# A change to a kernel

A Trainium2 kernel in raw Bass. Each change is traced through the code before it is run; then its result is given, and at the end why.

## The inputs

From the reference program:

~~~python
D_MODEL = 1024
BATCH = 1
SEQ = 256
DEPTH = 1
CONV_A_WIDTH = 512
CONV_A_K = 3
DN_HEADS = 8
DN_DK = 128
DN_DV = 128
DN_CONV_K = 5
CHUNK = 64
DN_QK = DN_HEADS * DN_DK
DN_VW = DN_HEADS * DN_DV
N_BRANCH = 2
D_FF = 2816
N_MOD = 9
EPS = 1e-6
SPLIT_SIZES = (
    CONV_A_WIDTH,
    CONV_A_WIDTH,
    CONV_A_WIDTH,
    2 * DN_QK + DN_VW,
    DN_VW,
    4 * DN_HEADS,
    N_BRANCH * D_MODEL,
)
IN_COLS = sum(SPLIT_SIZES)
SPLIT_OFFSETS = tuple(int(v) for v in np.cumsum(SPLIT_SIZES)[:-1])
DEPTH_2 = 2
N_MIXERS = 2
N_ATTN_LAYERS = (DEPTH_2 + 1) // 2
N_MLSTM_LAYERS = DEPTH_2 // 2
DA_HEADS = 8
DA_HEAD_DIM = 64
DA_V_DIM = 2 * DA_HEAD_DIM
DA_PROJ = 3 * DA_HEADS * 2 * DA_HEAD_DIM
Q_BLOCK = 128
REL_BUCKETS = 32
REL_MAX_DIST = 128
ML_HEADS = 4
ML_V_DIM = D_MODEL // ML_HEADS
ML_QK_DIM = ML_V_DIM // 2
ML_CHUNK = 64
CONV_WIDTH = 4
ML_QK_WIDTH = 2 * ML_HEADS * ML_QK_DIM
ML_V_WIDTH = ML_HEADS * ML_V_DIM
D_FF_2 = 4 * D_MODEL
_drawn_inputs = setup_inputs
def setup_inputs(seed=0):
    out = dict(first_inputs(seed))
    for name, value in second_inputs(seed + 1).items():
        if name != "x":
            out[name + "_2"] = value
    return out
def setup_inputs(seed=0):
    import zlib
    import numpy as np
    out = dict(_drawn_inputs(seed))
    spreads = {}
    factors = {'norm_ffn1': 4.169,
     'dn_norm': 8.0,
     'norm_ffn2': 7.014,
     'attn_lambda_q1_2': 8.0,
     'mlstm_norm_2': 2.844,
     'mlstm_b_i_2': 64.0,
     'mlstm_conv_b_2': 33.446,
     'mlstm_head_norm_2': 3.848}
    for name, (base, spread) in spreads.items():
        noise = np.random.default_rng([zlib.crc32(name.encode()), seed]).standard_normal(out[name].shape)
        drawn = base * np.exp(spread * noise) if base else spread * noise
        out[name] = __import__('jax').numpy.asarray(drawn.astype(out[name].dtype))
    for name, factor in factors.items():
        out[name] = (out[name] * factor).astype(out[name].dtype)
    return out
~~~

## The kernel

This version passes the check below. Parts that the changes do not touch are left out, as marked.

~~~python
from contextlib import ExitStack
import concourse.bass as bass
import numpy as np
from concourse import mybir
F32 = mybir.dt.float32
F32R = mybir.dt.float32r
ALU = mybir.AluOpType
ACT = mybir.ActivationFunctionType
AX = mybir.AxisListType
P = 128
S = 256
D = 1024
# ... lines 13 to 19 left out
CH = 64
HG = 4
# ... lines 22 to 40 left out
    same = (half[:, None] == half[None, :])
# ... lines 42 to 60 left out
    at, cols = {}, 0
    for k, v in parts.items():
        at[k] = (cols, v.shape[1])
# ... lines 64 to 78 left out
    after = np.where(k[None, :] >= q[:, None], 0.0, NEG)
# ... lines 80 to 83 left out
    at, cols = {}, 0
    for n, v in parts.items():
        at[n] = (cols, v.shape[1])
# ... lines 87 to 90 left out
        self.engine, self.sem, self.n = engine, sem, 0
# ... lines 92 to 97 left out
        self.engine, self.sem, self.n = engine, sem, {}
# ... lines 99 to 101 left out
class Plan:
    def __init__(self):
        self.slab, self.slabs, self.loads, self.sums, self.key = {}, [], [], {}, []
        self.uses, self.due = [0, 0, 0, 0], []
        self.shared, self.seen = {}, {0: 0, 1: 0, 10: 0}
    def weight(self, key, w, k0, nk, col, wide=False):
# ... lines 108 to 110 left out
        self.slabs.append((w, k0, nk, col, wide))
# ... lines 112 to 127 left out
        self.sums[key] = (b, self.uses[at] if at else self.uses[0] // 2)
# ... lines 129 to 140 left out
    def bank(self, *key):
        return self.sums[key]
def make_plan(A):
# ... lines 144 to 154 left out
    def columns(name, w, n, col=0):
# ... lines 156 to 218 left out
    for part in range(2):
        for j in range(2):
            plan.weight(("ao", part, j), A["attn_w_out_2"][0], 4 * part, 4, 2 * j * SLAB, True)
            plan.group("ao", part, j, 0)
            plan.group("ao", part, j, 1)
# ... lines 224 to 262 left out
def build(nc, A, out):
# ... lines 264 to 272 left out
    with ctx:
# ... lines 274 to 333 left out
        ktm = at("ktm", [P, 2, HG, P], F32, dl)
        vtm = at("vtm", [P, 2, HG, P], F32, dl + 4 * KB)
        decb = at("decb", [P, 4, HG, CH], F32, dl + 8 * KB)
        dec = at("dec", [P, 4, HG, CH], F32, dl + 12 * KB)
        st = at("st", [P, 2, HG, P], F32, dl + 8 * KB)
        bmat = at("bmat", [P, 4, HG, CH], F32, dl + 16 * KB)
        tmpc = at("tmpc", [P, 4, HG, CH], F32, dl + 20 * KB)
        oacc = at("oacc", [P, 2, HG, P], F32, dl + 20 * KB)
# ... lines 342 to 344 left out
        rr = at("rr", [P, HG, P], F32, dl + 24 * KB)
        vn = at("vn", [P, HG, P], F32, dl + 26 * KB)
# ... lines 347 to 349 left out
        vns = at("vns", [P, HG, P], F32, dl + 32 * KB)
        t3 = at("t3", [P, HG, P], F32, dl + 36 * KB)
        t1 = at("t1", [P, HG, P], F32, dl + 38 * KB)
        zs = [at("zs0", [P, HG, S], F32, dl + 40 * KB), at("zs1", [P, HG, S], F32, 92 * KB)]
        attm = at("attm", [P, 4, HG, CH], F32, 88 * KB)
# ... lines 355 to 390 left out
        nsq = at("nsq", [P, 2, S], F32, big + 55 * KB)
        ytm = [at(f"ytm{i}", [P, 2, S], F32, big + (57 + 2 * i) * KB) for i in range(2)]
        def row_at(p):
            return arow[4 if p == 13 else p % 2 + (2 if p in (14, 15) else 0)]
        def cs2(name):
            a, n = C2_at[name]
            return cst2[:, a - 384:a - 384 + n]
# ... lines 398 to 403 stand in the diff
        def s(name):
            if name not in SEM:
                SEM[name] = ctx.enter_context(nc.semaphore(name))
            return SEM[name]
        raw_loaded = [s(f"raw_loaded{r}") for r in range(SLOTS)]
        bank_free = {b: s(f"bank_free{b}") for b in (0, 1, 5, 6, 10, 13)}
# ... lines 410 to 415 left out
        TB, TX, TAB, TE, TG, TGN, TBN, TGS, TEG, TED, TES = range(11)
        TRK = TG
# ... lines 418 to 421 left out
        def pslice(ap, p):
            return ap[:, p * P:(p + 1) * P]
        def chunk(ap, c):
            o = (0, 2, 3, 1)[c] * CH
            return ap[:, o:o + CH]
        PAIR = [0, 1, 1, 0]
# ... lines 428 to 433 stand in the diff
            i = load_of[what]
            e.wait_ge(raw_loaded[i % SLOTS], 16 * (i // SLOTS) + 16)
            return i % SLOTS
        def raw_half(n, h):
            w, k0, nk, col, wide = plan.slabs[n]
            r = load_of[("weight", n)] % SLOTS
            if wide:
# ... lines 441 to 447 left out
        def low_ready(n, h):
            if h:
                return s("lo_ready1"), sum(raw_half(m, 1)[1] for m in range(n + 1))
            if by_pool(n):
                return s("lo_ready_pool"), by_gpsimd.index(n) + 1
            return s("lo_ready0"), by_vector.index(n) + 1
# ... lines 454 to 468 left out
        def _(sp):
            def load(i):
                kind, n = plan.loads[i]
                r = i % SLOTS
                if i >= SLOTS:
                    before, m = plan.loads[i - SLOTS]
                    if before == "ada":
                        p, a = divmod(m, 2)
                        if p in BY_VECTOR:
                            sp.wait_ge(s("row_sums"), 2 * BY_VECTOR.index(p) + a + 1)
                        else:
                            sp.wait_ge(s("ada_sums"), 2 * BY_TENSOR.index(p) + a + 1)
# ... lines 481 to 489 left out
                w, k0, nk, col, wide = plan.slabs[n]
                w = w.rearrange("(k p) n -> p k n", p=P)
                if wide:
# ... lines 493 to 496 left out
            for i in range(len(plan.loads)):
# ... lines 498 to 505 left out
                if 17 <= i < 21:
                    j, n = i - 17, ("a_log_fwd", "a_log_bwd", "dt_bias_fwd", "dt_bias_bwd")[i - 17]
                    sp.dma_start(abc[:, j, :], A[n].broadcast_to([P, HD])).then_inc(s("abc_in"), 16)
                if 21 <= i < 25:
                    j, n = i - 21, ("q1", "q2", "k1", "k2")[i - 21]
                    sp.dma_start(lamv[:, j, :], A[f"attn_lambda_{n}_2"].broadcast_to([P, 64])).then_inc(s("small_in"), 16)
# ... lines 512 to 519 left out
            for t in range(2):
                sp.wait_ge(s(f"y_ready{t}"), 2)
                cols = slice(t * 512, t * 512 + 512)
# ... lines 523 to 527 left out
        def _(pool):
            pool.memset(cpad, 0.0).then_inc(s("cpad_zero"), 1)
            for n in range(LAST + 1):
# ... lines 531 to 537 left out
                if plan.key[n][0] == "aqkv" and 4 <= AQKV.index(plan.key[n][1]) < 8:
                    if AQKV.index(plan.key[n][1]) == 4:
                        pool.wait_ge(s("first_rstd"), 1)
                    c = AQKV.index(plan.key[n][1]) - 4
# ... lines 542 to 548 left out
        def _(pe):
# ... lines 550 to 564 left out
            def mod_sums(p):
                if p in BY_VECTOR:
                    pe.wait_ge(s("row_sums"), 2 * BY_VECTOR.index(p) + 2)
# ... lines 568 to 575 left out
            def half(n, h, b, hl, first, last, ready=None, between={}):
                w, k0, nk, col, wide = plan.slabs[n]
                i = (2 * n + h) % HALVES
                sem, count = low_ready(n, h)
                ks = range(0, 4) if wide else kparts(nk)[h]
# ... lines 581 to 611 left out
            def u_ready(norm):
                return s("u_ready"), 8 * SPLIT.index(norm), 1
# ... lines 614 to 623 left out
            def squares(norm, tiles=(0, 1, 6, 7)):
                v = NORMS.index(norm)
# ... lines 626 to 744 left out
            def mixer():
# ... lines 746 to 768 left out
                follow.next("d_dp")
                columns("wb", 4, U, (s("yb_ready"), 0, 4))
                columns("wo", 4, (lambda k: mg_hl[:, k]), (s("mg_ready"), 0, 2), then="ffn2", pair=16)
            def gates():
                pe.wait_ge(s("wba_in"), 16)
                pe.wait_ge(s("uf_full"), 1)
                for p in range(2):
                    for side, rows in enumerate(SIDES):
# ... lines 777 to 794 left out
            def delta(hh, fill):
                H = [hh * HG + h for h in range(HG)]
                idn = cs("ident")
                if hh:
                    follow.next("d_dp")
                pe.wait_ge(s("silu_done"), 4 + 6 * hh)
                for p in range(2):
                    for h in range(HG):
                        for side in range(2):
# ... lines 804 to 806 left out
                            pe.matmul(bank(6)[SIDES[side], o:o + CH], kc, kc, start=True, stop=True)
                            mm = pe.matmul(bank(7)[SIDES[side], o:o + CH], kc, chunk(qkv[:, H[h], :], c),
# ... lines 809 to 817 left out
                follow.next("d_ap")
# ... lines 819 to 827 left out
                def over(rows, n):
                    return rows if n < 2 else SIDES[1 - SIDES.index(rows)]
                def pieces(b, left, right, into, out_of):
                    for q in range(2):
                        for h in range(HG):
                            for rows in SIDES:
                                for j in range(2):
# ... lines 835 to 839 left out
                                    if q == 1 and h == HG - 1 and rows == SIDES[1]:
# ... lines 841 to 843 left out
                follow.next("d_dp")
                for _ in range(2):
                    follow.next("d_ap")
                pieces(4, pcs, unit, stay, stay)
                fill("a5")
                follow.next("d_ap")
                pe.wait_ge(s("silu_done"), 6 + 6 * hh)
                turned(2, 2 * HD)
                follow.next("d_dp")
                for j in range(2):
                    follow.next("d_ap")
                for level in range(5):
                    if level:
                        for j in range(2):
                            follow.next("d_dp")
                    pieces(4, bmat, unit, over, stay)
                    if not level:
                        follow.next("d_dp")
                    pieces(6, amat, lambda rows, n, h: bmat[rows, n, h, :], over, stay)
                    fill(f"p{level}")
                    for j in range(2):
                        follow.next("d_ap")
                        follow.next("d_dp")
                    pieces(2, tmat, lambda rows, n, h: pcs[rows, n, h, :], stay, over)
                    fill(f"l{level}")
                for j in range(2):
                    follow.next("d_dp")
                for n in range(4):
                    p = PAIR[n]
                    fill(f"s{n}a")
                    if n:
                        for b, base in ((2, HD), (3, 0)):
                            follow.next("d_dp")
                            for h in range(HG):
                                for d in range(2):
                                    side = side_of(n, d)
                                    c = 3 - p if side else p
                                    mm = pe.matmul(bank(b)[SIDES[side], h * P:(h + 1) * P],
                                                   chunk(qkv[:, base + H[h], :], c), st[:, d, h, :],
                                                   start=True, stop=True)
# ... lines 884 to 908 stand in the diff
                    spread(1)
                fill("e")
                for p in range(2):
                    follow.next("d_dp")
                    for h in range(HG):
                        mm = pe.transpose(bank(2 + p)[:, h * P:(h + 1) * P], oacc[:, p, h, :], idn)
                    mm.then_inc(s("d_pd"), 1)
            def attention():
# ... lines 917 to 919 left out
                def scores(h):
# ... lines 921 to 923 left out
                    for blk, (o, n) in enumerate(((256, 128), (0, 256))):
                        for m in range(2):
                            r = slice(64 * m, 64 * m + 64)
# ... lines 927 to 959 left out
                def out_turned(part):
                    pe.wait_ge(s("a_on"), part + 1)
                    for h in range(4):
                        for t in range(2):
                            mm = pe.transpose(bank(OUT_BANKS[part][h // 2])[:, (h % 2) * S + t * P:(h % 2) * S + (t + 1) * P],
                                              otm[:, t, 4 * part + h, :], cs("ident"))
# ... lines 966 to 1023 left out
                for part in range(2):
                    for c in range(4):
                        b = open_bank("ao", part, c // 2, c % 2)
                        half(plan.slab[("ao", part, c // 2)], c % 2, b, lambda k: a_hl[k // 4][:, k % 4], True, True,
                             (s("a_ready"), 0, 2))
                        if part == 0:
# ... lines 1030 to 1155 left out
        def _(act):
            chain = Chain(act, s("act_order"))
            link = chain.link
            def split_hi(n, h):
# ... lines 1160 to 1167 left out
                act.copy(w_hi[t % HALVES][:, 0:k, :], src).then_inc(hi_ready, 1)
# ... lines 1169 to 1173 left out
            def low_out(key):
                b, before = plan.bank(*key)
                filled(key)
                for m in range(2):
                    op = act.copy(lowp[b != 10][:, m, :], two(b - 10 + m)[:, 1, :])
                op.then_inc(s(f"low_out{b}"), 1)
            def row_out(p):
                b, before = plan.bank("ada", p)
                act.wait_ge(s("ada_sums"), 2 * BY_TENSOR.index(p) + 2)
                if turn(p) >= 2:
                    act.wait_ge(s("mod_sums"), turn(p) - 1)
                act.copy(row_at(p), bank(b)).then_inc(bank_free[b], 1)
            def table(f):
                act.activation(act_mark, cc[:, 1:2], f)
            def norm(name):
                v = NORMS.index(name)
# ... lines 1190 to 1200 left out
            def shifted(name):
                first = 8 * SPLIT.index(name)
# ... lines 1203 to 1213 left out
            def fresh(name, key, c):
# ... lines 1215 to 1222 left out
                sl = slice(2 * c, 2 * c + 2)
# ... lines 1224 to 1229 left out
            def ffn(name, norm_name, then):
# ... lines 1231 to 1236 left out
                def mid(i):
                    act.wait_ge(s("mid_f"), MID[name] + i + 1)
                    act.copy(mid_hi[:, 2 * i:2 * i + 2, :], mt).then_inc(s("mid_hi_ready"), 1)
# ... lines 1240 to 1262 left out
            def evict(key, dst, f=None):
                b, _ = plan.bank(*key)
                filled(key)
                op = act.copy(dst, two(b)) if f is None else act.activation(dst, two(b), f)
# ... lines 1267 to 1301 left out
            link(act.copy(brow, bank(6)[0:8, 0:384]))
# ... lines 1303 to 1313 left out
            def take(kind, key, after):
                if kind == "qkv":
# ... lines 1316 to 1322 left out
                    act.copy(pad[n % 2][:, :, 2:2 + S], two(b))
# ... lines 1324 to 1329 left out
                elif kind == "b":
                    b, before = plan.bank(kind, key)
                    act.wait_ge(bank_free[b], before + 1)
                    sl = slice(2 * key, 2 * key + 2)
                    act.copy(ya_hl[:, sl, 0, :], yaf[:, sl, :]).then_inc(s("ya_hi_ready"), 1)
# ... lines 1335 to 1368 left out
            def mixer():
# ... lines 1370 to 1373 left out
                for i in range(HEADSTART):
                    next(pieces)
                    if i == 0:
                        act.wait_ge(s("u_ready"), 8 * SPLIT.index("mix") + 8)
# ... lines 1378 to 1382 left out
                    if i == 9:
                        act.wait_ge(s("brow_out"), 16)
                        act.dma_start(bias_dram, bias_row.broadcast_to([P, 8 * 384])).then_inc(s("bias_copies"), 16)
                    if i == 2:
                        row_out(13)
                    if i == 3:
                        act.wait_ge(s("ba_ps"), 1)
                        act.activation(tk(TB).rearrange("p (a b) -> p a b", a=2),
# ... lines 1391 to 1399 left out
                    if i == 7:
                        act.wait_ge(s("g_ps"), 1)
                        act.copy(tk(TGS), bank(4)[:, 0:32]).then_inc(s("gs_ready"), 1)
# ... lines 1403 to 1406 left out
                        act.activation(tk(TED), tk(TED), ACT.Exp).then_inc(s("eg_ready"), 1)
# ... lines 1408 to 1418 left out
                for j in range(4):
                    ahead(plan.slab[("wb", j)])
                    act.wait_ge(s("mg_f"), j + 1)
                    act.copy(mg_hi[:, 2 * j:2 * j + 2, :], yao[j // 2][:, 2 * (j % 2):2 * (j % 2) + 2, :])\
# ... lines 1423 to 1430 left out
            def heads_hi(c):
                act.copy(u_hi[:, 4 * c:4 * c + 4, :], qkv[:, 4 * c:4 * c + 4, :]).then_inc(s("yb_hi_ready"), 1)
            def delta(hh, fill):
                def b4(i):
                    return bank(i).rearrange("p (h c) -> p h c", h=HG)
                flat = lambda x: x.rearrange("q n h c -> q (n h c)")
                act.wait_ge(s("silu_done"), 4 + 6 * hh)
# ... lines 1438 to 1444 stand in the diff
                act.wait_ge(s("ssk_ready"), hh + 1)
                act.activation(tk(TE)[:, 0:8], tk(TX)[:, 16:24], ACT.Sqrt).then_inc(s("d_ad"), 1)
                fill("a1b")
                fill("a2")
                for j in range(2):
                    follow.next("d_pa")
                    act.copy(flat(amat[:, 2 * j:2 * j + 2]), bank(4 + j)).then_inc(s("d_ap"), 1)
                fill("a5")
                for p in range(2):
                    follow.next("d_pa")
                    op = act.copy(vtm[:, p, :, :], b4(2 + p))
                op.then_inc(s("d_ad"), 1)
                for level in range(5):
                    for j in range(2):
                        follow.next("d_pa")
                        act.copy(flat(tmat[:, 2 * j:2 * j + 2]), bank(4 + j)).then_inc(s("d_ap"), 1)
                    fill(f"p{level}")
                    fill(f"l{level}")
                for n in range(4):
                    fill(f"s{n}a")
                    if n:
                        follow.next("d_pa")
                        for h in range(HG):
                            e = tk(TEG).rearrange("q (n h) -> q n h", n=4)[:, n, hh * HG + h:hh * HG + h + 1]
                            op = act.activation(t3[:, h, :], bank(3)[:, h * P:(h + 1) * P], ACT.Copy, scale=e)
# ... lines 1470 to 1476 stand in the diff
                    heads_hi(0)
                fill("e0")
                follow.next("d_da")
                act.activation(tk(TE, 8), tk(TX, 8), ACT.Sqrt, bias=cc[:, 0:1], scale=1.0 / P).then_inc(s("d_ad"), 1)
                fill("e")
                if hh == 0:
# ... lines 1483 to 1489 left out
            def mlp(name, norm_name, then):
                first = MID[name]
                def mid(j):
                    act.wait_ge(s("mid_f"), first + j + 1)
                    act.copy(mid_hi[:, 2 * j:2 * j + 2, :], (mt, mt2)[j % 2]).then_inc(s("mid_hi_ready"), 1)
# ... lines 1495 to 1507 left out
            def attention():
# ... lines 1509 to 1518 left out
                def values(g):
                    act.wait_ge(s("a_vT"), g + 1)
                    act.copy(vt2[:, :, 2 * g:2 * g + 2, :], bank(4).rearrange("p (t h c) -> p t h c", t=2, h=2))\
                        .then_inc(s("a_v"), 1)
                def turned(h):
# ... lines 1524 to 1526 left out
                    act.copy(aT[h % 4], bank(6)[:, 0:384]).then_inc(s("a_aT"), 1)
# ... lines 1528 to 1537 left out
                def roots(part):
                    act.wait_ge(s("a_o"), 4 * part + 4)
                    r = stat[:, 16:32].rearrange("p (t h) -> p t h", t=2)[:, :, 4 * part:4 * part + 4]
                    act.activation(r, r, ACT.Sqrt, bias=cc[:, 0:1], scale=1.0 / P).then_inc(s("a_rms"), 1)
                def high(part):
                    for b in range(2):
                        act.wait_ge(s("a_oT"), 2 * part + b + 1)
                        act.activation(a_hl[part][:, 2 * b:2 * b + 2, 0, :], two(OUT_BANKS[part][b]), ACT.Copy, scale=lam[:, 6:7])\
                            .then_inc(s("a_uhi"), 1)
                act.wait_ge(s("bias_copies"), 16)
                for part, o, n in ((tz[:, :, 0:S], P - 1, S), (tz[:, :, S:S + P], 2 * P - 1, P)):
                    act.dma_start(part, bass.AP(tensor=bias_dram.tensor, offset=o,
# ... lines 1550 to 1553 left out
                act.wait_ge(s("ss_ready"), NORMS.index("attn") + 1)
# ... lines 1555 to 1610 left out
            def mlstm():
# ... lines 1612 to 1619 left out
                def values(h):
                    act.wait_ge(s("m_vT"), h + 1)
                    act.copy(vt3[:, :, 2 * h:2 * h + 2, :], bank(7).rearrange("p (t m c) -> p t m c", t=2, m=2))\
# ... lines 1623 to 1646 left out
                def high(h):
                    act.wait_ge(s("m_uf"), h + 1)
                    act.copy(m_hl[0][:, 2 * h:2 * h + 2, :], uf[:, 2 * h:2 * h + 2, :]).then_inc(s("m_uhi"), 1)
# ... lines 1650 to 1663 left out
                act.copy(acol, bank(3)[:, 384:400].rearrange("p (t h) -> p t h", t=2)).then_inc(s("m_acol_in"), 1)
# ... lines 1665 to 1713 left out
        def _(dve):
            chain = Chain(dve, s("dve_order"))
            link = chain.link
            mul, add, sub = ALU.mult, ALU.add, ALU.subtract
# ... lines 1718 to 1731 left out
            def mod_out(p):
                b, before = plan.bank("mod", p)
                dve.wait_ge(s("mod_sums"), turn(p) + 1)
                dve.tensor_tensor(modc[:, 4 * p:4 * p + 4], bank(b)[:, 0:4], prm[:, B_ADA + 4 * p:B_ADA + 4 * p + 4], add)\
                    .then_inc(bank_free[b], 1)
                dve.wait_ge(bank_free[b], before + 1)
            def rows(p, a):
                done = 2 * BY_VECTOR.index(p) + a
# ... lines 1740 to 1745 left out
                for k in range(4):
                    x, c = raw4[r][:, k, :], cpad[:, 4 * a + k, 0:1]
                    op = (dve.scalar_tensor_tensor(row, x, c, row, mul, add) if a or k else
# ... lines 1749 to 1754 left out
            def square(c):
                sl = slice(2 * c, 2 * c + 2)
                dve.tensor_tensor(uf[:, sl, :], hT[:, sl, :], hT[:, sl, :], mul).then_inc(s("sq_ready"), 1)
            def summed(name, c):
                if c == 0 or c == 3 and name not in LATE[:-1]:
                    return
                dve.wait_ge(s("sq_ready"), 4 * NORMS.index(name) + c + 1)
                op = dve.tensor_tensor(uf[:, 0:2, :], uf[:, 0:2, :], uf[:, 2 * c:2 * c + 2, :], add)
# ... lines 1763 to 1775 left out
            def root(name):
                dve.wait_ge(s("rms_ready"), [n for n in NORMS if not n.startswith("mlp")].index(name) + 1)
                link(dve.reciprocal(rstd, rms))
            def low(name, c):
                dve.wait_ge(s("u_hi_ready"), 8 * SPLIT.index(name) + 2 * c + 2)
# ... lines 1781 to 1786 left out
            def shifted_low(name, k):
                dve.wait_ge(s("u_hi_ready"), 8 * SPLIT.index(name) + k + 1)
                dve.scalar_tensor_tensor(u_lo[:, k, :], uf[:, k, :], mod_at(MODS[name])[:, k:k + 1],
                                         u_hi[:, k, :].bitcast(F32), add, sub).then_inc(s("u_ready"), 1)
# ... lines 1791 to 1836 left out
            def ffn(name, norm_name, gate, then):
# ... lines 1838 to 1845 left out
                def mid_low(i):
                    dve.wait_ge(s("mid_hi_ready"), MID[name] + i + 1)
                    sl = slice(2 * i, 2 * i + 2)
# ... lines 1849 to 1909 left out
            def take(kind, key, low):
# ... lines 1911 to 1923 left out
                elif kind == "v":
# ... lines 1925 to 1927 left out
                    sl = slice(2 * key, 2 * key + 2)
# ... lines 1929 to 1943 left out
            def conv(n, m):
                k = 8 * (n % 6 // 2) + HG * (n // 6) + 2 * (n % 2) + m
                y = cacc[n % 2][:, m, :]
                for t in (0, 1, 3, 4):
                    w = prm[:, CONV_DN + 24 * t + k:CONV_DN + 24 * t + k + 1]
                    x = pad[n % 2][:, m, t:t + S]
                    op = dve.scalar_tensor_tensor(y, x, w, y, mul, add)
# ... lines 1951 to 1954 left out
            def conv_a(t):
                for m in range(4):
                    w = prm[:, CONV_A + 4 * t + m:CONV_A + 4 * t + m + 1]
                    x = cv[:, m, t:t + S]
                    op = (dve.tensor_scalar(yaf[:, m, :], x, w, None, mul) if t == 0 else
                          dve.scalar_tensor_tensor(yaf[:, m, :], x, w, yaf[:, m, :], mul, add))
                link(op)
            def ya_low(j):
                sl = slice(2 * j, 2 * j + 2)
# ... lines 1964 to 2003 left out
            def mixer():
# ... lines 2005 to 2013 left out
                dve.tensor_reduce(lam[:, 0:2], lamv[:, 0:2, :], AX.X, add).then_inc(s("a_lam"), 1)
                pieces = fill_pieces(FIRST + FILL)
                for i in range(HEADSTART):
# ... lines 2017 to 2019 left out
                    if i == 4:
# ... lines 2021 to 2023 left out
                        link(dve.tensor_scalar(lam[:, 4:5], lam[:, 4:5], -LAMBDA_INIT, None, add))
                        link(dve.tensor_scalar(lam[:, 6:7], prm[:, SUBLN:SUBLN + 1], 1.0 - LAMBDA_INIT, None, mul))
                    if i == 7:
                        dve.wait_ge(s("gs_ready"), 1)
                        dve.wait_ge(s("eg_ready"), 1)
                        dve.tensor_tensor(tk(TED), bank(4)[:, 32:64], tk(TGS), sub).then_inc(s("dg_ready"), 1)
# ... lines 2030 to 2043 left out
                for j in range(4):
# ... lines 2045 to 2047 left out
                    sl = slice(2 * (j % 2), 2 * (j % 2) + 2)
# ... lines 2049 to 2051 left out
                    dve.tensor_tensor(x, x, mt, add).then_inc(s("mg_f"), 1)
# ... lines 2053 to 2061 left out
            def gates():
# ... lines 2063 to 2065 left out
                link(dve.tensor_tensor(v2(TX), bank(3)[:, 0:64].rearrange("p (a b) -> p a b", a=2)[:, :, 16:32],
                                       abc[:, None, 2:4, :].rearrange("p o a b -> p o (a b)").broadcast_to([P, 2, 16]), add))
                dve.scalar_tensor_tensor(tk(TAB), tk(TX), -1.0, tk(TX), mul, ALU.max).then_inc(s("sp_abs"), 1)
                dve.wait_ge(s("sp_ln"), 1)
                link(dve.scalar_tensor_tensor(tk(TX), tk(TX), 0.0, tk(TAB), ALU.max, add))
                link(dve.scalar_tensor_tensor(v2(TG), v2(TX), -1.0, tok[:, TE:TE + 1, 0:16].broadcast_to([P, 2, 16]),
                                              mul, mul))
                for src, dst in ((TG, TGN), (TB, TBN)):
                    for side, rows in enumerate(SIDES):
# ... lines 2075 to 2082 left out
            def wide(x, w):
                return x[:, :, None].broadcast_to([P, HG, w])
            def over(x, m):
                return x[:, None, :].broadcast_to([P, m, CH])
            def decay_rows(hh):
                dve.wait_ge(s("g_ready"), 1)
                for n in range(4):
                    op = dve.tensor_tensor(dec[:, n], wide(of(TGN, hh)[:, n], CH), over(cs("c01" if n < 2 else "c23"), HG), mul)
                op.then_inc(s("g_dp"), 1)
            def decay_logits(hh):
                dve.wait_ge(s("g_pd"), hh + 1)
                for n in range(4):
                    src = bank(2 + n // 2)[:, (n % 2) * S:(n % 2 + 1) * S].rearrange("q (h c) -> q h c", h=HG)
                    op = dve.tensor_tensor(dec[:, n], src, wide(of(TGS, hh)[:, n], CH), sub)
                link(op)
                for n in range(4):
                    op = dve.tensor_tensor(dec[:, n], dec[:, n], over(cs("neg01" if n < 2 else "neg23"), HG), add)
                op.then_inc(s("g_da"), 1)
            def heads_low(c):
                dve.wait_ge(s("yb_hi_ready"), c + 1)
                sl = slice(4 * c, 4 * c + 4)
                dve.tensor_tensor(u_lo[:, sl, :], qkv[:, sl, :], u_hi[:, sl, :].bitcast(F32), sub)\
                    .then_inc(s("yb_ready"), 1)
            def delta(hh, fill):
                hs = slice(hh * HG, hh * HG + HG)
                t4 = lambda r: of(r, hh)
# ... lines 2109 to 2113 left out
                link(dve.tensor_reduce(ssk, own, AX.X, add))
                dve.tensor_scalar(ssk, ssk, EPS, None, add).then_inc(s("ssk_ready"), 1)
# ... lines 2116 to 2118 left out
                dve.tensor_tensor(t4(TRK)[:, 0:2], t4(TBN)[:, 0:2], r2, mul)
                dve.tensor_tensor(t4(TRK)[:, 2], t4(TBN)[:, 2], r2[:, 1], mul)
                link(dve.tensor_tensor(t4(TRK)[:, 3], t4(TBN)[:, 3], r2[:, 0], mul))
                dve.wait_ge(s("g_ad"), hh + 1)
                for n in range(4):
                    op = dve.tensor_tensor(decb[:, n], dec[:, n], wide(t4(TRK)[:, n], CH), mul)
                link(op)
                def by_pair(b, n):
                    return bank(b).rearrange("q (p h c) -> q p h c", p=2, h=HG)[:, PAIR[n]]
                for n in range(4):
                    op = dve.tensor_tensor(pcs[:, n], by_pair(6, n), decb[:, n], mul)
                link(op)
                dve.memset(cc[:, 3:4], 0.0).then_inc(s("d_dp"), 1)
                lv = cs("levels").rearrange("q (l c) -> q l c", l=6)
                link(dve.tensor_tensor(flat(tmpc), flat(pcs), over(lv[:, 0], 4 * HG), mul))
                dve.tensor_tensor(flat(bmat), over(cs("identc"), 4 * HG), flat(tmpc), sub).then_inc(s("d_dp"), 1)
# ... lines 2135 to 2143 stand in the diff
                rs = tk(TE, 16)
                nk = rs[:, 0:8].rearrange("q (p h) -> q p h", p=2)
                link(dve.reciprocal(rs[:, 8:16], rs[:, 8:16]))
                link(dve.tensor_scalar(rs[:, 8:16], rs[:, 8:16], float(P) ** -0.5, None, mul))
                link(dve.tensor_tensor(tk(TX)[:, 8:16], rs[:, 8:16], rs[:, 8:16], mul))
                fill("a5")
                for level in range(5):
                    mask = lv[:, level + 1:level + 2, :].broadcast_to([P, 2 * HG, CH])
                    for j in range(2):
                        follow.next("d_pd")
                        dve.tensor_tensor(flat(pcs[:, 2 * j:2 * j + 2]), bank(6 + j).rearrange("q (m c) -> q m c", c=CH),
                                          mask, mul).then_inc(s("d_dp"), 1)
                    fill(f"p{level}")
                    for j in range(2):
                        follow.next("d_pd")
                        x = flat(bmat[:, 2 * j:2 * j + 2])
                        dve.tensor_tensor(x, x, bank(2 + j).rearrange("q (m c) -> q m c", c=CH), sub)\
                            .then_inc(s("d_dp"), 1)
                    if level == 4:
                        follow.next("d_ad")
                        dve.tensor_tensor(rr, vtm[:, PAIR[0]], wide(nk[:, PAIR[0]], P), mul).then_inc(s("d_dp"), 1)
                    fill(f"l{level}")
                def squared(p):
                    link(dve.tensor_tensor(osq[:, p], oacc[:, p], oacc[:, p], mul))
                    link(dve.tensor_reduce(tk(TX, 8)[:, HG * p:HG * p + HG], osq[:, p], AX.X, add))
                for n in range(4):
                    p = PAIR[n]
                    fill(f"s{n}a")
                    if n:
                        link(dve.tensor_tensor(t1, vtm[:, p], wide(nk[:, p], P), mul))
                        follow.next("d_pd")
                        for h in range(HG):
                            op = dve.scalar_tensor_tensor(rr[:, h, :], bank(2)[:, h * P:(h + 1) * P],
                                                          t4(TAB)[:, n, h:h + 1], t1[:, h, :], mul, add)
                        op.then_inc(s("d_dp"), 1)
                    fill(f"s{n}b")
# ... lines 2180 to 2187 stand in the diff
                            for d in range(2):
                                es = tok[:, TES + side_of(n, d), :].rearrange("q (n h) -> q n h", n=4)[:, n, hs]
                                op = dve.tensor_tensor(st[:, d], st[:, d], wide(es, P), mul)
# ... lines 2191 to 2206 stand in the diff
                        link(op)
                squared(0)
                dve.tensor_tensor(tk(TX, 8), tk(TX, 8), tk(TX)[:, 8:16], mul).then_inc(s("d_da"), 1)
                if hh:
                    heads_low(0)
                else:
# ... lines 2213 to 2220 left out
                for p in range(2):
                    dve.tensor_tensor(oacc[:, p], oacc[:, p], wide(tk(TE, 8)[:, HG * p:HG * p + HG], P), mul)\
                        .then_inc(s("d_dp"), 1)
# ... lines 2224 to 2233 left out
                op.then_inc(s("d_dp"), 1)
                if hh == 1:
                    dve.memset(cc[:, 3:4], 0.0).then_inc(s("d_da"), 1)
            def mlp(name, norm_name, then):
                def mid_low(j):
                    dve.wait_ge(s("mid_hi_ready"), MID[name] + j + 1)
                    sl = slice(2 * j, 2 * j + 2)
                    dve.tensor_tensor(mid_lo[:, sl, :], (mt, mt2)[j % 2], mid_hi[:, sl, :].bitcast(F32), sub)\
                        .then_inc(s("mid_ready"), 1)
                for j in range(16):
# ... lines 2244 to 2251 left out
                    if j == 1:
                        dve.wait_ge(s("ss_ready"), NORMS.index(norm_name) + 1)
                        link(dve.tensor_scalar(rms, bank(2)[:, 0:S], 1.0 / D, EPS, mul, add))
# ... lines 2255 to 2276 left out
            def evict(key, dst, r):
                b, _ = plan.bank(*key)
                filled(key)
                return dve.tensor_tensor(dst, two(b), r[:, None, :].broadcast_to([P, 2, S]), mul).then_inc(bank_free[b], 1)
            def attention():
# ... lines 2282 to 2285 left out
                dve.scalar_tensor_tensor(mt[:, 0, :], rms, EPS * D, bank(2)[:, S:2 * S], mul, add).then_inc(s("second_ss"), 1)
# ... lines 2287 to 2290 left out
                def scores(h):
# ... lines 2292 to 2295 left out
                    for m in range(2):
                        op = dve.scalar_tensor_tensor(x[:, m, :], bank(2 + m)[:, 0:384], 64 ** -0.5, tz[:, h, :], mul, add)
# ... lines 2298 to 2302 left out
                def combine(h):
# ... lines 2304 to 2311 left out
                    for blk, (o, n) in enumerate(((256, 128), (0, 256))):
                        op = dve.scalar_tensor_tensor(a[:, o:o + n], x[:, 1, o:o + n], r[:, 2 + blk:3 + blk], x[:, 0, o:o + n], mul, add)
                    op.then_inc(s("a_comb"), 1)
                def normed(part):
                    dve.wait_ge(s("a_rms"), part + 1)
                    r = stat[:, 16:32].rearrange("p (t h) -> p t h", t=2)[:, :, 4 * part:4 * part + 4]
                    link(dve.reciprocal(r, r))
                    for t in range(2):
                        x = otm[:, t, 4 * part:4 * part + 4, :]
                        op = dve.tensor_tensor(x, x, r[:, t, :, None].broadcast_to([P, 4, P]), mul)
                    op.then_inc(s("a_on"), 1)
                def lows(part):
                    for b in range(2):
                        dve.wait_ge(s("a_uhi"), 2 * part + b + 1)
                        x = a_hl[part][:, 2 * b:2 * b + 2]
                        dve.scalar_tensor_tensor(x[:, :, 1, :], two(OUT_BANKS[part][b]), lam[:, 6:7], x[:, :, 0, :].bitcast(F32), mul, sub)\
# ... lines 2328 to 2363 left out
                dve.tensor_tensor(wg2g, wg2, g2[:, :, None].broadcast_to([P, KD, 2 * ML_H]), mul)\
                    .then_inc(s("wg_ready"), 1)
                combine(6)
                def added(part, c, then):
                    dve.wait_ge(halves_done, 2 * plan.slab[("ao", part, c // 2)] + c % 2 + 1)
                    residual(("ao", part, c // 2, c % 2), c, then)
# ... lines 2370 to 2387 left out
            def mlstm():
                IG, X, T, LF, AR, CM, NCM, EM, ONE = range(9)
                row = lambda k: rows2[0:4, k, :]
                def take(i):
                    kind, j = MSLABS[i]
                    if kind == "mqk":
                        evict((kind, j), pad2[MSILU.index(j) % 2][:, :, 3:3 + S], rstd)
                    else:
                        evict((kind, j), vo[:, 2 * j:2 * j + 2, :], rstd)
                def conv2(e):
# ... lines 2398 to 2401 left out
                    for t in range(4):
                        for m in range(2):
                            c = CONV2 + 8 * t + 2 * MSILU[e] + m
                            w, x, y = prm[:, c:c + 1], pad2[e % 2][:, m, t:t + S], cac2[e % 2][:, m, :]
                            op = (dve.tensor_scalar(y, x, w, None, mul) if t == 0 else
                                  dve.scalar_tensor_tensor(y, x, w, y, mul, add))
# ... lines 2408 to 2410 left out
                def logits():
# ... lines 2412 to 2414 left out
                    dve.tensor_scalar(row(IG), row(IG), bif[:, 0:1], None, add)
                    link(dve.tensor_scalar(row(X), row(X), bif[:, 1:2], None, add))
                    dve.memset(row(ONE), 1.0)
                    dve.scalar_tensor_tensor(row(T), row(X), -1.0, row(X), mul, ALU.max).then_inc(s("m_x"), 1)
                def scans():
                    dve.wait_ge(s("m_ln"), 1)
                    link(dve.scalar_tensor_tensor(row(LF), row(X), 0.0, row(T), ALU.min, sub))
                    link(dve.tensor_tensor_scan(row(X), row(ONE), row(LF), 0.0, mul, add))
# ... lines 2423 to 2425 left out
                    dve.tensor_tensor(row(EM), row(X), row(CM), add).then_inc(s("m_m"), 1)
                def spread(h):
                    rowp, x = bank(2)[:, (h % 2) * S:(h % 2 + 1) * S], ex2[h % 2]
                    dve.wait_ge(s("m_row"), h // 2 + 1)
                    dve.tensor_tensor(x[:, 0:S], rowp, cs2("after"), add)
                    dve.tensor_tensor(x[:, S:S + P], rowp[:, P:S], cs2("after")[:, 0:P], add).then_inc(s("m_d"), 1)
# ... lines 2432 to 2438 left out
                def squared(g):
                    dve.wait_ge(s("m_em"), 1)
                    dve.wait_ge(s("m_ss"), 2 * g + 2)
                    sl = slice(4 * g, 4 * g + 4)
# ... lines 2443 to 2451 left out
                    dve.scalar_tensor_tensor(root2[:, sl], ss2[:, sl], 1.0 / 256, dsq2[:, sl], mul, add).then_inc(s("m_r2"), 1)
                def normed(g):
# ... lines 2454 to 2456 left out
                    for h in (2 * g, 2 * g + 1):
                        if h >= 2:
                            dve.wait_ge(s("m_T"), h - 1)
                        dve.tensor_tensor(ytm[h % 2], two(5 + h % 2),
                                          root2[:, 2 * h:2 * h + 2, None].broadcast_to([P, 2, S]), mul).then_inc(s("m_y"), 1)
# ... lines 2462 to 2469 left out
                def lows(h):
                    dve.wait_ge(s("m_uhi"), h + 1)
                    sl = slice(2 * h, 2 * h + 2)
# ... lines 2473 to 2564 left out
~~~

## The check

Each version is built for the chip and then run in the instruction-level simulator with its race detector on. The run must end, and the outputs must be finite and agree with the reference within bounds. A version can fail by a data race, a semaphore race, a deadlock, NaN or inf, wrong values, a read of memory that it has not written, or a refusal by the build. The simulator fills memory that was never written with NaN and refuses most reads of bytes that still belong to an earlier tile. The race detector takes semaphore waits and drains, with what follows from them, as order. Queue order serves between TensorE's matmuls and transposes, except in the row-tile case below; on another engine it does not order a compute instruction's write after an earlier compute instruction's read, whatever the distance. It also counts as data races, when nothing orders them, two engines on one PSUM bank and 32-partition quadrant, reads included; two matmuls from different row tiles of one tiling mode into one bank and quadrant; and two Pool instructions in which different Q7 cores both read or both write the same 16 partitions, the cores being counted from each operand's start partition. A wait on an engine's compute instruction covers its earlier compute instructions. Most reads of SBUF or PSUM bytes last written under another tensor's name are refused, padding included.

## Change 1, to the kernel above

~~~diff
--- before.py
+++ after.py
@@ -398,6 +398,8 @@
         ps = [ctx.enter_context(nc.psum_tensor(f"ps{i}", [P, 512], F32)) for i in range(8)]
         def bank(i):
             return ps[i][:, :]
+        def two_heads(b, part):
+            return bank(b)[:, part * S:(part + 1) * S].rearrange("q (h c) -> q h c", h=2)
         def two(b):
             return bank(b).rearrange("p (k t) -> p k t", k=2)
         SEM = {}
@@ -428,6 +430,9 @@
         SIDES = (slice(0, CH), slice(CH, P))
         def side_of(n, d):
             return d if n < 2 else 1 - d
+        def crossed(h, rows):
+            return SIDES[1 - SIDES.index(rows)] if h >= HG // 2 else rows
+        QUARTERS = [(h, rows) for g in range(HG // 2) for rows in SIDES for h in (g, g + HG // 2)]
         def kparts(nk):
             return (range(0, min(4, nk)), range(4, nk))
         def arrived(e, what):
@@ -884,25 +889,24 @@
                             mm.then_inc(s("d_pd" if b == 2 else "d_pa"), 1)
                     fill(f"s{n}b")
                     follow.next("d_dp")
-                    for h in range(HG):
-                        for rows in SIDES:
-                            mm = pe.matmul(bank(4)[rows, h * P:(h + 1) * P], bmat[rows, n, h, :], rr[rows, h, :],
-                                           start=True, stop=True)
+                    for h, rows in QUARTERS:
+                        mm = pe.matmul(bank(4 + h // 2)[crossed(h, rows), h % 2 * P:(h % 2 + 1) * P], bmat[rows, n, h, :], rr[rows, h, :],
+                                       start=True, stop=True)
                     mm.then_inc(s("d_pd"), 1)
                     fill(f"s{n}c")
                     follow.next("d_dp")
                     if n < 3:
                         for h in range(HG):
                             for d in range(2):
-                                rows = SIDES[side_of(n, d)]
-                                mm = pe.matmul(bank(6 + d)[:, h * P:(h + 1) * P], ktm[rows, p, h, :], vns[rows, h, :],
+                                rows = crossed(h, SIDES[side_of(n, d)])
+                                mm = pe.matmul(bank(6 + (d if h < 2 else 1 - d))[:, h * P:(h + 1) * P], ktm[rows, p, h, :], vns[rows, h, :],
                                                start=True, stop=True)
                         mm.then_inc(s("d_pd"), 1)
                     follow.next("d_ap")
-                    for h in range(HG):
-                        for rows in SIDES:
-                            mm = pe.matmul(bank(5)[rows, h * P:(h + 1) * P], attm[rows, n, h, :], vn[rows, h, :],
-                                           start=True, stop=True)
+                    for h, rows in QUARTERS:
+                        x = crossed(h, rows)
+                        mm = pe.matmul(bank(4 + h // 2)[rows, (2 + h % 2) * P:(3 + h % 2) * P], attm[x, n, h, :], vn[x, h, :],
+                                       start=True, stop=True)
                     mm.then_inc(s("d_pd"), 1)
                 fill("e0")
                 if hh == 0:
@@ -1438,7 +1442,10 @@
                 act.activation(sqq, qkv[:, hh * HG:hh * HG + HG, :], ACT.Square).then_inc(s("d_ap"), 1)
                 for p in range(2):
                     follow.next("d_pa")
-                    act.copy(ktm[:, p, :, :], b4(4 + p)).then_inc(s("d_ap"), 1)
+                    act.copy(ktm[:, p, 0:2, :], b4(4 + p)[:, 0:2, :])
+                    for rows in SIDES:
+                        op = act.copy(ktm[crossed(2, rows), p, 2:4, :], b4(4 + p)[rows, 2:4, :])
+                    op.then_inc(s("d_ap"), 1)
                 fill("a1")
                 follow.next("d_pa")
                 act.activation(tk(TE)[:, 8:16], bank(2)[:, 8:16], ACT.Sqrt, bias=cc[:, 0:1]).then_inc(s("d_ap"), 1)
@@ -1470,7 +1477,9 @@
                         op.then_inc(s("d_ad"), 1)
                     fill(f"s{n}b")
                     follow.next("d_dp", (25 + 3 * hh, 4, 4, 4)[n])
-                    act.copy(vn, b4(4)).then_inc(s("d_ap"), 1)
+                    for g in range(2):
+                        op = act.copy(vn[:, 2 * g:2 * g + 2], two_heads(4 + g, 0))
+                    op.then_inc(s("d_ap"), 1)
                     fill(f"s{n}c")
                 if hh:
                     filled(("ga", 3))
@@ -2135,9 +2144,13 @@
                 fill("a1")
                 fill("a1b")
                 for n in range(4):
-                    op = dve.tensor_tensor(attm[:, n], by_pair(7, n), decb[:, n], mul)
+                    dve.tensor_tensor(attm[:, n, 0:2], by_pair(7, n)[:, 0:2], decb[:, n, 0:2], mul)
+                    for rows in SIDES:
+                        op = dve.tensor_tensor(attm[crossed(2, rows), n, 2:4], by_pair(7, n)[rows, 2:4], decb[rows, n, 2:4], mul)
                 op.then_inc(s("d_dp"), 1)
-                dve.tensor_tensor(t4(TED), t4(TED), t4(TRK), mul)
+                dve.tensor_tensor(t4(TB)[:, :, 0:2], t4(TED)[:, :, 0:2], t4(TRK)[:, :, 0:2], mul)
+                for rows in SIDES:
+                    dve.tensor_tensor(t4(TB)[crossed(2, rows), :, 2:4], t4(TED)[rows, :, 2:4], t4(TRK)[rows, :, 2:4], mul)
                 link(dve.tensor_scalar(t4(TAB), t4(TEG), -1.0, None, mul))
                 fill("a2")
                 follow.next("d_ad")
@@ -2180,8 +2193,11 @@
                     if n == 3:
                         squared(1)
                     follow.next("d_pd")
-                    b4 = bank(4).rearrange("q (h c) -> q h c", h=HG)
-                    dve.tensor_tensor(vns, b4, wide(t4(TED)[:, n], P), mul).then_inc(s("d_dp"), 1)
+                    for g in range(2):
+                        hs2 = slice(2 * g, 2 * g + 2)
+                        op = dve.tensor_tensor(vns[:, hs2], two_heads(4 + g, 0),
+                                               t4(TB)[:, n, hs2, None].broadcast_to([P, 2, P]), mul)
+                    op.then_inc(s("d_dp"), 1)
                     fill(f"s{n}c")
                     if n < 3:
                         if n:
@@ -2191,16 +2207,19 @@
                             link(op)
                         follow.next("d_pd")
                         for d in range(2):
-                            bd = bank(6 + d).rearrange("q (h c) -> q h c", h=HG)
-                            op = (dve.tensor_tensor(st[:, d], st[:, d], bd, add) if n else dve.tensor_copy(st[:, d], bd))
+                            for g in range(2):
+                                y, x = st[:, d, 2 * g:2 * g + 2], two_heads(6 + (1 - d if g else d), g)
+                                op = dve.tensor_tensor(y, y, x, add) if n else dve.tensor_copy(y, x)
                         op.then_inc(s("d_dp"), 1)
                     if n:
                         follow.next("d_ad")
                         if n >= 2:
                             link(dve.tensor_tensor(t3, t3, oacc[:, p], add))
                     follow.next("d_pd")
-                    b5 = bank(5).rearrange("q (h c) -> q h c", h=HG)
-                    op = dve.tensor_tensor(oacc[:, p], t3, b5, add) if n else dve.tensor_copy(oacc[:, p], b5)
+                    for g in range(2):
+                        hs2 = slice(2 * g, 2 * g + 2)
+                        y, x = oacc[:, p, hs2], two_heads(4 + g, 1)
+                        op = dve.tensor_tensor(y, t3[:, hs2], x, add) if n else dve.tensor_copy(y, x)
                     if n < 3:
                         op.then_inc(s("d_dp"), 1)
                     else:
~~~

### Trace

1. Hunks in order.
- a. `two_heads(b, part)`: columns `part*256:(part+1)*256` of bank b, viewed [P,2,128].
- b. `crossed(h, rows)` swaps the 64-partition sides for h ≥ 2; `QUARTERS` lists 8 (h, rows) pairs.
- c. PE: `bmat·rr` goes to banks 4/5, columns 0:256; the state matmuls get new rows and banks 6/7; `attm·vn` goes to banks 4/5, columns 256:512.
- d. ACT: `ktm` copy in three parts, heads 2:4 crossed.
- e. ACT: `vn` from banks 4 and 5.
- f. DVE: `attm` heads 2:4 crossed; TED·TRK goes to row TB of `tok`, no longer in place.
- g. DVE: `vns` from banks 4/5 times TB.
- h. DVE: `st` from banks 6/7 and `oacc` from banks 4/5, in halves.
No semaphore, wait or allocation is added or removed.

2. First PE group. `QUARTERS` = (0,S0),(2,S0),(0,S1),(2,S1),(1,S0),(3,S0),(1,S1),(3,S1), with S0 = 0:64 and S1 = 64:128. The Trainium skill, "TensorE: Matmul & The Clock Gate", takes the row tile from the operands' start partition and the column tile from the output's, at 0/32/64/96.
- (0,S0): row tile 0, bank 4, partitions 0:64, columns 0:128.
- (2,S0): row tile 0, bank 5, partitions 64:128, columns 0:128.
- (2,S1): row tile 64, bank 5, partitions 0:64.
- (3,S1), last: row tile 64, bank 5, partitions 0:64, columns 128:256.
Do two row tiles meet in one bank and quadrant? Bank 4 quadrants 0–1 see only tile 0 and quadrants 2–3 only tile 64; bank 5 is the mirror. They do not meet.

3. Third group, `x = crossed(h, rows)`. h=0,S0: tile 0, bank 4, 0:64, columns 256:384. h=2,S0: operands at S1, tile 64, bank 5, partitions 0:64, columns 256:384. h=3,S1: tile 0, bank 5, 64:128, columns 384:512. Each bank and quadrant keeps the row tile of step 2, and the highest column is 512.

4. State matmuls, n=0 (`side_of` = d). h=0,d=0: S0, bank 6. h=0,d=1: S1, bank 7. h=2,d=0: crossed to S1, bank 7. h=2,d=1: S0, bank 6. Bank 6 gets only tile 0, bank 7 only tile 64. At n=2 (`1 - d`): h=0,d=0 is S1 in bank 6, h=2,d=1 is crossed(S0) = S1 in bank 6; again one tile per bank. The change of tile from n=1 to n=2 lies behind the DVE `st` read and PE's `follow.next("d_dp")`.

5. Two engines on banks 4/5. The Trainium skill, "PSUM — Partial Sum Buffer", warns that disjoint columns of one bank and quadrant still collide, reads included. Is ACT's `vn` read behind DVE's `vns` read, now on both banks? `d_dp` increments for hh=0: memset 1, `bmat` 2, `attm` 3, five levels × 4 = 23, `rr` 24, `vns` 25. ACT follows `(25 + 3 * hh, 4, 4, 4)[n]`. Per later trip: `st`, `oacc`, `rr`, `vns` = 4. For hh=1 the tail adds two `oacc` scalings and one final increment = 3. All constants agree, and the increment sits on the g=1 `vns` op, whose wait covers g=0. ACT reads after both.

6. PE writes columns 256:512 of banks 4/5. Before it stand `follow.next("d_dp")` (`vns`) and `follow.next("d_ap")` (on the second `vn` copy). Both readers are finished. DVE's `oacc` read follows `d_pd` from the last matmul, so it is also behind ACT. On the next trip PE takes two `d_dp` in `for b, base in ((2, HD), (3, 0))` (`st`, `oacc`) and a third (`rr`) before rewriting columns 0:256. At n=3 `link(op)` closes the read and the later `d_dp` increments cover it before the next `delta`. The bodies of `fill` and `spread` are left out; their banks cannot be read off.

7. `start=True` in a shared bank. By the same PSUM page it clears written-bits over the bank and quadrants, not data. Every matmul here is `start=True, stop=True`, nothing accumulates, and columns 0:256 have been consumed by then.

8. Values, heads 2 and 3.
- Bank 5 holds the side-`rows` result at `crossed(h, rows)`; `vn[:, 2:4] = two_heads(5, 0)` copies all 128 partitions, head 2 from 0:128 and head 3 from 128:256, so `vn` is crossed.
- `attm[crossed(2, rows), n, 2:4]` = `by_pair(7, n)[rows]·decb[rows]`, crossed too. `attm[x]`, `vn[x]` both carry side `rows`, and the output lands uncrossed at `rows`. `oacc[:, p, 2:4]` reads `two_heads(5, 1)`, matching `(2 + h % 2) * P`.
- `vns[:, 2:4]` multiplies crossed bank data by crossed TB.
- `ktm[crossed(2, rows), p, 2:4]` is crossed, so step 4's operands carry side `side_of(n, d)`. The result is in bank `6 + 1 - d`, columns 256:512; DVE reads `two_heads(6 + (1 - d if g else d), g)`, for g=1, d=0 bank 7, 256:512. It matches.
Heads 0 and 1 keep their sides; their `oacc` source is bank 4, 256:512, as written.

9. Other readers of the altered layouts. In the printed lines `ktm`, `vn`, `vns` and `attm` are read only by these matmuls, and the scaled TED only by `vns`, which now reads TB. Lines 2109–2118, which define `own` and `r2`, are partly left out.

10. Row TB. ACT writes it at `i == 3`; DVE reads it in `gates` into TBN. Is the new write ordered after that read on the same engine? `link(dve.tensor_reduce(ssk, own, ...))` and the later links in `delta` wait on subsequent DVE instructions, which covers it. The three new writes cover all 128 partitions × 4 × heads 0:2 and 2:4 of the group, without overlap, under the name `tok`. `link(dve.tensor_scalar(t4(TAB), ...))` directly after them orders them before the `vns` read. TRK was closed by `link(... t4(TRK)[:, 3] ...)`. hh=1 writes other columns.

11. Legality. The crossed DVE ops have either two SBUF inputs both at `rows`, or one PSUM and one SBUF input at `rows`; only the output moves, between 0 and 64, over 64 partitions. The Trainium skill, "VectorE: DVE Perf Modes", ties the refusal and the hang to SBUF inputs that start apart, and its model treats the output's start quadrant as a separate quantity. The inputs here start together. The ACT `ktm` copies have one PSUM input and an SBUF output at 0 or 64. Shapes agree: [64,2,128], [64,2,64], [64,4,2], and `[:, n, hs2, None]` broadcasts to [P,2,128]. No instruction takes two PSUM inputs.

12. Split instructions. Every split keeps one increment on its last op, so all `follow` counts stand and no wait loses its match.

13. Weighing. No printed line shows a collision, a missing order, an unwritten read or a mismatch of sides. The riskiest new access is PE's `attm·vn` write into banks 4/5 beside the columns that ACT and DVE read; `follow.next("d_ap")` before that loop, behind ACT's own wait on `d_dp`, closes it. What remains open is the partition-shifted outputs at build and the omitted `fill` code. The forecast is a pass.

Verdict before the run: it passes the check (chance of passing: 82 in 100).

### Result

The version passed the check. It also gave the right result on a Trainium2 chip.

## Why change 1 passed

A near version failed with a data race:

~~~text
PsumBankConflict: PSUM bank conflict (core 0): PE WRITE(ps6) and the earlier PE WRITE(ps6) both use PSUM bank 6, partitions 0-31, and nothing orders them: the earlier instruction is PE instruction #2556 and engine PE is only synchronized with PE instructions through #2529. PSUM collision: two Tensor Engine matmuls from different row tiles (stationary operands at SBUF partitions 0 and 64, tiling mode 64x128) write the same PSUM bank quadrant (partitions 0-127 and 0-127) without ordering. The PE array runs different row tiles of one tiling mode concurrently; on trn2 this is NRT error 1004 (PSUM_COLLISION) at 4 or more fp32 columns per matmul and silently wrong sums at 1-2 columns.
[cut]
~~~

From that version to this one:

~~~diff
--- before.py
+++ after.py
@@ -900,5 +900,5 @@
                             for d in range(2):
                                 rows = crossed(h, SIDES[side_of(n, d)])
-                                mm = pe.matmul(bank(6 + d)[:, h * P:(h + 1) * P], ktm[rows, p, h, :], vns[rows, h, :],
+                                mm = pe.matmul(bank(6 + (d if h < 2 else 1 - d))[:, h * P:(h + 1) * P], ktm[rows, p, h, :], vns[rows, h, :],
                                                start=True, stop=True)
                         mm.then_inc(s("d_pd"), 1)
@@ -2208,6 +2208,7 @@
                         follow.next("d_pd")
                         for d in range(2):
-                            bd = bank(6 + d).rearrange("q (h c) -> q h c", h=HG)
-                            op = (dve.tensor_tensor(st[:, d], st[:, d], bd, add) if n else dve.tensor_copy(st[:, d], bd))
+                            for g in range(2):
+                                y, x = st[:, d, 2 * g:2 * g + 2], two_heads(6 + (1 - d if g else d), g)
+                                op = dve.tensor_tensor(y, y, x, add) if n else dve.tensor_copy(y, x)
                         op.then_inc(s("d_dp"), 1)
                     if n:
~~~

The rule comes from the Trainium skill, "PSUM — Partial Sum Buffer", and the message agrees with it. Matmuls from different row tiles of one tiling mode must not write one bank and quadrant unordered, even at disjoint columns; queue order on TensorE does not separate them.

The exposed place is the state update. `rows = crossed(h, SIDES[side_of(n, d)])` sends heads 2 and 3 to the other row tile, and each output fills all 128 partitions. The near version kept `bank(6 + d)`. At n=0, d=0, heads 0 and 1 use operands at partition 0 and heads 2 and 3 at partition 64, all into bank 6 with no wait between them. This fits the message: `ps6`, stationary operands at 0 and 64, mode 64x128, partitions 0-127 twice. The message does not name the source lines, but the repair changes no other matmul, so the fault lies in this loop; only the exact trip is not certain. In the original kernel `bank(6 + d)` was safe because `rows` depended only on n and d.

`bank(6 + (d if h < 2 else 1 - d))` restores one row tile per bank per trip: bank 6 has tile 0 at n=0 and 1, tile 64 at n=2. That switch lies behind `follow.next("d_dp")`. The read `two_heads(6 + (1 - d if g else d), g)` follows the swap; without it `st` heads 2:4 would take the other `d` (not run).

The trace in hindsight. One step overstates, without harm: step 12 says that every split keeps one increment on its last op, but the three `TB` products carry none, as the single `TED` product had none; `link(dve.tensor_scalar(t4(TAB), ...))` after them gives their order. Step 4 decided it: it ran the state matmuls and found one row tile per bank. Step 13 ranked the `attm·vn` write as riskiest, while the near version failed at step 4's lines. Step 5's count holds (3 + 20 + 2 = 25, then 4 per trip, 28 for hh=1), though its tail crosses omitted lines. Steps 6, 9 and 10 rested on left-out code: `fill`, `spread`, other readers of `ktm` and TB, and the bodies of `link` and `of`. Step 11 had no stated rule permitting shifted outputs. The build and the chip run settle the shifted outputs; the race detector's pass settles the `fill` banks for the check.

To carry over. When a change moves matmul operands between partitions 0 and 64, list for each PSUM bank and quadrant which row tile writes it between two waits, in every matmul that reads the moved tiles. Then check that the readers follow any bank swap.
